# A change to a kernel

A Trainium2 kernel in Tile. Each change is traced through the code before it is run; then its result is given, and at the end why.

## The inputs

From the reference program:

~~~python
D_MODEL = 1024
BATCH = 1
SEQ = 128
DEPTH = 1
DEC_BATCH = 1
DEC_SEQ = 512
PAST_LEN = 256
GRID_W = 64
ML_HEADS = 4
ML_HEAD_DIM = D_MODEL // ML_HEADS
ML_WIDTH = ML_HEADS * ML_HEAD_DIM
DA_HEADS = 8
DA_HEAD_DIM = D_MODEL // (2 * DA_HEADS)
DA_V_DIM = 2 * DA_HEAD_DIM
DA_QK_WIDTH = 2 * DA_HEADS * DA_HEAD_DIM
DA_WIDTH = DA_HEADS * DA_V_DIM
D_FF = 2816
N_MOD = 9
N_GATE_COLS = 4 * ML_HEADS
CHUNK = 128
Q_BLOCK = 128
ROPE_BASE = 10000.0
EPS = 1e-6
IN_SIZES = (ML_WIDTH, ML_WIDTH, ML_WIDTH, ML_WIDTH, N_GATE_COLS,
            DA_QK_WIDTH, DA_QK_WIDTH, DA_WIDTH, D_MODEL, D_MODEL)
D_IN = 4 * ML_WIDTH + N_GATE_COLS + 2 * DA_QK_WIDTH + DA_WIDTH + 2 * D_MODEL
kernel_name = 'diffusion_hybrid_mlstm_diffattn_step'
~~~

The reference program's inputs, by name, type and shape:

~~~text
x_prompt: float32 [1, 128, 1024]
x_sample: float32 [1, 512, 1024]
c: float32 [1, 1024]
cache_k: float32 [1, 1, 256, 8, 2, 64]
cache_v: float32 [1, 1, 256, 8, 128]
state_C: float32 [1, 1, 2, 4, 256, 256]
state_n: float32 [1, 1, 2, 4, 256]
state_m: float32 [1, 1, 2, 4]
c_ctx: float32 [1024]
w_ada: float32 [1, 1024, 9216]
b_ada: float32 [1, 9216]
g_norm: float32 [1, 3, 1024]
ffn1_w1: float32 [1, 1024, 2816]
ffn1_w3: float32 [1, 1024, 2816]
ffn1_w2: float32 [1, 2816, 1024]
ffn2_w1: float32 [1, 1024, 2816]
ffn2_w3: float32 [1, 1024, 2816]
ffn2_w2: float32 [1, 2816, 1024]
w_in: float32 [1, 1024, 9232]
b_gate: float32 [1, 16]
g_qn: float32 [1, 64]
g_kn: float32 [1, 64]
lam_q1: float32 [1, 64]
lam_k1: float32 [1, 64]
lam_q2: float32 [1, 64]
lam_k2: float32 [1, 64]
g_sub: float32 [1, 128]
g_mh: float32 [1, 4, 256]
w_br_m: float32 [1, 1024, 1024]
w_br_d: float32 [1, 1024, 1024]
w_out: float32 [1, 1024, 1024]
~~~

## The kernel

This version passes the check below. Parts that the changes do not touch are left out, as marked.

~~~python
from contextlib import ExitStack, contextmanager
import concourse.bass as bass
import concourse.tile as tile
from concourse import mybir
from concourse._compat import with_exitstack
F32 = mybir.dt.float32
F32R = mybir.dt.float32r
BF16 = mybir.dt.bfloat16
AF = mybir.ActivationFunctionType
ALU = mybir.AluOpType
AX = mybir.AxisListType
PSUM = bass.MemoryType.PSUM
DRAM = bass.MemoryType.DRAM
D = 1024
F = 2816
NS = 512
NP = 128
T = NS + NP
HALF = T // 2
KT = D // 128
# ... lines 21 to 26 left out
def tile_trunk(ctx: ExitStack, tc: tile.TileContext, a: dict):
# ... lines 28 to 42 left out
    def act(*args, **kw):
        return placed(nc.scalar.activation(*args, **kw))
# ... lines 45 to 65 left out
    def natural_log_exp():
        tc.keep_in_program_order(nc.scalar.preload_act_table_set("natural_log_exp_and_others"))
    cp = ctx.enter_context(tc.tile_pool(name="const", bufs=1))
    rawp = ctx.enter_context(tc.tile_pool(name="raw", bufs=2))
    wp = ctx.enter_context(tc.tile_pool(name="wring", bufs=2))
    hp = ctx.enter_context(tc.tile_pool(name="hh", bufs=1))
    dp = ctx.enter_context(tc.tile_pool(name="scratch", bufs=1, space=DRAM))
    in_order = [True]
    def dma(out, in_):
        ins = nc.sync.dma_start(out=out, in_=in_)
        if in_order[0]:
            tc.keep_in_program_order(ins)
        return ins
    def load(pool, shape, src, **kw):
        t = pool.tile(shape, F32, **kw)
        dma(t, src)
        return t
    right = ExitStack()
    ntmp = right.enter_context(tc.tile_pool(name="ntmp", bufs=1, side="right"))
    def residual():
        stack = ExitStack()
        pool = stack.enter_context(tc.tile_pool(name="x1", bufs=1, side="right", reuse_waits="tile"))
# ... lines 88 to 108 left out
    def half(hf):
        return slice(hf * HALF, (hf + 1) * HALF)
    def load_raw(src):
        return load(rawp, [128, 2048], src, tag="raw", name="raw")
    def split_into(h, lo, src, raw=None):
        raw = load_raw(src) if raw is None else raw
# ... lines 115 to 117 left out
    def split_w(src, pool=None, tag="w", raw=None):
# ... lines 119 to 126 left out
    class Banks:
        def __init__(self, pool):
            self.pool, self.order = pool, list(range(8))
        def tile(self, shape, dtype, tag, name):
            i = self.order.pop(0)
            self.order.append(i)
            return self.pool.tile(shape, dtype, tag=f"b{i}", name=name)
# ... lines 134 to 137 left out
    def rstd_of(pool, ss, inv_n, shape, tag, bufs=1, ytag=None, ybufs=1):
# ... lines 139 to 174 left out
    def add_residual(x, ps, d, hf, gate):
        c0 = hf * HALF
        for s0, s1, j in SEGS[hf]:
            ins = stt(x[d][:, s0:s1], ps[:, s0 - c0 : s1 - c0], gate[:, d, j : j + 1], x[d][:, s0:s1], ALU.mult, ALU.add)
# ... lines 179 to 183 left out
    FIRST_GROUPS = ((0, 4), (4, 8), (8, FB))
    def acc_tile(psum):
        return psum.tile([128, 512], F32, tag="mm", name="ps_f")[:, :HALF]
    class Granule:
        def __init__(self, nk, fetch):
            self.nk, self.fetch = nk, fetch
        def load(self):
            self.raw = rawp.tile([128, 2048], F32, tag="raw", name="raw")[:, : 512 * self.nk].rearrange("p (k n) -> p k n", n=256)
            return self.fetch(self.raw)
        def two(self, pool, tag, n, bufs):
            return [pool.tile([128, n], F32R, tag=tag + c, name="w" + tag, bufs=bufs)[:, : n // 4 * self.nk] for c in "HL"]
        def parts(self, fp):
            nk, raw = self.nk, self.raw
            lo, hi = raw[:, :, 0:128], raw[:, :, 128:256]
            B, C = self.two(fp, "B", 1024, 2), self.two(fp, "C", 512, 3)
# ... lines 199 to 217 left out
    class Whole(Granule):
        def split(self, fp=None, t=None):
            flat = self.raw.rearrange("p k n -> p (k n)")
            n = 512 * self.nk
            if t is not None:
                pass
            elif fp is None:
                t = [((0, n, h),) for h in self.two(wp, "w", 2048, None)]
            else:
                B, C = ([fp.tile([128, m], F32R, tag=tag + c, name="w" + tag, bufs=b) for c in "HL"] for tag, m, b in (("B", 1024, 2), ("C", 512, 3)))
                t = [((0, 1024, B[i]), (1024, n, C[i])) for i in range(2)]
            for (c0, c1, lw) in t[1]:
                ((h0, h),) = [(p0, p) for p0, p1, p in t[0] if p0 <= c0 and c1 <= p1]
                h = h[:, c0 - h0 : c1 - h0]
                act(h, flat[:, c0:c1], AF.Copy)
                tt(vec, lw, flat[:, c0:c1], h.bitcast(F32), ALU.subtract)
            self.t = t
# ... lines 235 to 239 left out
    class Winograd:
        def operand_sums(self, pair):
# ... lines 242 to 245 left out
            places = {
# ... lines 247 to 283 left out
        def copy_of(self, p, tag, bufs=1):
# ... lines 285 to 287 left out
        def products(self, work, between, then=(), ahead=None, prepared=False, narrow=0):
# ... lines 289 to 294 left out
            if ahead is not None:
                with tc.issue_after(work[0][0].split_at):
                    work[1][0].parts(self.fp)
                with tc.issue_after(work[1][0].parts_at):
                    ahead()
            for i, (gr, A, done, used) in enumerate(work):
# ... lines 301 to 304 left out
                if i + 2 < n:
                    work[i + 2][0].load()
                elif then:
                    then[i + 2 - n].load()
                if not last and (i > 0 or ahead is None):
                    with tc.issue_after(gr.split_at):
                        work[i + 1][0].parts(self.fp)
# ... lines 312 to 316 left out
                act(Y, X, AF.Copy)
# ... lines 318 to 322 left out
                if not last:
                    work[i + 1][0].sums()
                elif then:
                    then[0].split()
# ... lines 327 to 350 left out
        def add(self, p, u):
            t = self.tmp.tile([128, HALF], F32, tag="nrt", name="t")
            tt(vec, t, p, u, ALU.add)
            return t
    class HalfStep(Winograd):
        def __init__(self, n, fp, tmp, psum, w1, w3, w2, summed):
            self.summed = summed
            self.fp, self.tmp, self.psum, self.w1, self.w3, self.w2 = fp, tmp, psum, w1, w3, w2
            hm = [hp.tile([128, 2, 2, 4, HALF], F32R, tag=t, name="hm") for t in ("hH", "hL")]
            self.part = {(0, 0): hm[0][:, 0], (1, 0): hm[0][:, 1], (1, 1): hm[1][:, 0], (0, 1): hm[1][:, 1]}
            self.g_dram = dp.tile([7, 128, 2, FB, HALF], F32, name=f"g_dram{n}")
            self.up = [
                Granule(4, lambda raw, src=src: dma(raw, src)) for b in range(1, FB) for src in (w1[b], w3[b])
# ... lines 364 to 372 left out
        def begin_gated(self, b):
            self.Q, n = (Q, 8) if b in self.summed else (PLAIN_Q, 4)
            self.SO = self.fp.tile([128, 8, HALF], F32, tag="SO", name="SO")[:, :n]
        def silu_tile(self, f, hf):
            return self.tmp.tile([128, HALF], F32, tag=("nsq", "nt")[f], name="s", bufs=2)
        def gate_plain(self, f, hf, p):
            s = self.silu_tile(f, hf)
            self.at_act = act(s, p[0], AF.Silu)
            tt(vec, self.SO[:, self.Q[f, hf]], p[1], s, ALU.mult)
        def store_g(self, SO, b):
            n = 4
            if b in self.summed:
                self.gated_sums(SO)
                n = 7
            for tag, c0, c1 in (("gA", 0, 4), ("gB", 4, 7)):
# ... lines 388 to 394 stand in the diff
        def gated_sums(self, SO):
            tt(vec, SO[:, S1], SO[:, A21], SO[:, A22], ALU.add)
            tt(vec, SO[:, S3], SO[:, A11], SO[:, A21], ALU.subtract)
            tt(vec, SO[:, S2], SO[:, S1], SO[:, A11], ALU.subtract)
            tt(vec, SO[:, S4], SO[:, A12], SO[:, S2], ALU.subtract)
        def up_done(self, b):
            box = {}
            def of_w1(f, hf, p, u):
                box[f, hf] = s = self.silu_tile(f, hf)
                if u is not None:
                    self.at_vec = tt(vec, s, p, u, ALU.add)
                    p = s
                act(s, p, AF.Silu)
            def of_w3(f, hf, p, u):
                if (f, hf) == (0, 0):
                    self.begin_gated(b)
                    box["SO"] = self.SO
                if u is not None:
                    p = self.add(p, u)
                self.at_vec = tt(vec, box["SO"][:, self.Q[f, hf]], p, box.pop((f, hf)), ALU.mult)
                if len(box) == 1:
                    self.store_g(box["SO"], b)
            return of_w1, of_w3
        def fetch_w2(self, b0, b1, j):
            def f(raw):
                n = b1 - b0
                for h in range(2):
                    ins = dma(raw[:, h * n : (h + 1) * n], self.w2[b0:b1, :, h, 256 * j : 256 * j + 256].rearrange("b p n -> p b n"))
                return ins.ins
# ... lines 424 to 429 left out
        def run_first(self, x, gate, final, between, ahead):
            work, up = self.work, self.ops
            down = {q: [Whole(b1 - b0, self.fetch_w2(b0, b1, j)) for j in range(4)] for q, (b0, b1) in enumerate(FIRST_GROUPS) if q != 1}
            at = [
# ... lines 434 to 437 left out
            def fetch(q, i, eng=nc.gpsimd):
                b0, b1 = FIRST_GROUPS[q]
                eng.dma_start(out=at[q][i][:, :, : b1 - b0].bitcast(F32), in_=self.g_dram[i, :, :, b0:b1, :])
            def moving(q, moves):
                return lambda i: fetch(q, moves[i]) if i in moves else None
            work[-1][3] = moving(0, {S1: 0, S2: 1, A12: 3, S3: 2})
            self.products(work, between, down[0][:2], ahead, prepared=True)
            x = x()
            def unit(q, j, f, hf):
# ... lines 447 to 449 left out
                for kh in range(2):
                    op = at[q][PLAIN_Q[kh, hf]]
                    for b in range(n):
                        w = [down[q][j].w(i, n * kh + b, f) for i in range(2)]
                        mm3(p, *w, op[:, 0, b], op[:, 1, b], kh + b == 0, kh == 1 and b == n - 1)
                self.at_vec = add_residual(x, p, 2 * j + f, hf, gate)
            def seven(j):
                def done(f, hf, p, u):
                    if u is not None:
                        p = self.add(p, u)
                    self.at_vec = add_residual(x, p, 2 * j + f, hf, gate)
                b0, b1 = FIRST_GROUPS[1]
                used = moving(2, {A11: 0, A12: 2, S3: 3} if j == 3 else {})
# ... lines 463 to 474 stand in the diff
                for hf in range(2):
                    between(len(work) + j, hf)
                    for f in range(2):
                        unit(0, j, f, hf)
                    if (j, hf) == (3, 0):
                        fetch(1, A12)
                        fetch(1, S3)
# ... lines 482 to 488 stand in the diff
            self.products(mid, between_seven, down[2][:2], prepared=True)
            for j in range(4):
# ... lines 491 to 497 stand in the diff
                        unit(2, j, f, hf)
                        final(2 * j + f, hf)
            for j in range(1, 4):
                for f in range(2):
                    unit(2, j, f, 1)
                    final(2 * j + f, 1)
        def run(self, x, gate, final, ahead, aside):
# ... lines 505 to 507 left out
            down = [Whole(n, self.fetch_w2(0, n, j)) for j in range(4)]
            up = self.ops
            at = [[up[i] for i in (A11, S1, S2, A12)], [up[i] for i in (S3, S4, A22)], None]
            def fetch(q, i, eng=nc.sync):
                b0, b1 = ((0, n), *GROUPS)[q]
                eng.dma_start(out=at[q][i][:, :, : b1 - b0].bitcast(F32), in_=self.g_dram[i, :, :, b0:b1, :])
            work = self.up_work()
            work[-1][3] = lambda i: {A11: lambda: fetch(0, 0), S1: lambda: fetch(0, 1), S2: lambda: fetch(0, 2), A12: lambda: fetch(0, 3)}.get(i, nothing)()
            def between(i, at):
                if (i, at) == (0, 1):
                    with tc.issue_after(work[1][0].split_at):
                        aside(i, at)
                else:
                    aside(i, at)
            self.products(work, between, down[:2], ahead)
            at[1] += [self.fp.tile([128, 2, 4, HALF], F32R, tag=tag, name="op") for tag in ("gA", "SO")] + at[0][:2]
            x = x()
            def down_done(q, j):
                def done(f, hf, p, u):
# ... lines 527 to 529 left out
                    add_residual(x, p, d, hf, gate)
# ... lines 531 to 535 left out
                return done, used
            last = [
                [Granule(b1 - b0, self.fetch_w2(b0, b1, j)), lambda i, q=q: at[q][i], *down_done(q, j)]
                for q, (b0, b1) in zip((1, 2), GROUPS) for j in range(4)
            ]
            at[2] = at[0][2:] + at[1][:5]
            moves = {A11: S2, S1: A12, S2: S3, A12: A22, S3: S4}
            for j in range(4):
# ... lines 544 to 549 stand in the diff
                    down[j + 1].split()
                else:
                    last[0][0].parts(self.fp)
                    last[0][0].sums()
                for hf in range(2):
                    for f in range(2):
                        p = acc_tile(self.psum)
                        for kh in range(2):
                            op = at[0][PLAIN_Q[kh, hf]]
                            for b in range(n):
                                w = [down[j].w(i, n * kh + b, f) for i in range(2)]
                                mm3(p, *w, op[:, 0, b], op[:, 1, b], kh + b == 0, kh == 1 and b == n - 1)
                        add_residual(x, p, 2 * j + f, hf, gate)
# ... lines 563 to 565 left out
            def load_last(load=last[3][0].load):
                with tc.issue_after(load()):
# ... lines 568 to 571 left out
    csil_dram = dp.tile([2, D], F32, name="csil_dram")
# ... lines 573 to 575 left out
    class Columns:
        def __init__(self, n):
            self.todo, self.then, self.next, self.left = list(range(n)), {}, [], [8] * (n // 8)
        def place(self, n, csil, load, ahead=2):
            self.n, self.csil, self.load, self.ahead = n, csil, load, ahead
            self.fetch()
# ... lines 582 to 585 left out
        def tile(self, behind=None):
            self.n -= 1
            n, (raw, junk) = self.todo.pop(0), self.next.pop(0)
            ct = 16 + n
            with ExitStack() as st:
                if behind is not None:
                    st.enter_context(tc.issue_after(behind.ins))
                for v in range(2):
                    placed(vec.tensor_tensor_reduce(
                        out=junk, in0=raw, in1=self.csil[:, v, :], op0=ALU.mult, op1=ALU.add, scale=1.0, scalar=0.0,
                        accum_out=mod[:, ct, v : v + 1],
                    ))
            self.fetch()
            m = n // 8
            self.left[m] -= 1
            if self.left[m] == 0:
                j = slice(16 + 8 * m, 24 + 8 * m)
                tt(vec, mod[:, j, :], mod[:, j, :], b_ada[:, j, None].to_broadcast([128, 8, 2]), ALU.add)
                if m in self.then:
                    self.then[m]()
    x_dram = dp.tile([128, KT, T], F32, name="x_dram")
    hh2 = []
    stats = []
    with ExitStack() as ph:
        fp = ph.enter_context(tc.tile_pool(name="ffn1", bufs=1))
        psum = Banks(ph.enter_context(tc.tile_pool(name="ps1", bufs=1, space=PSUM)))
        small = fp.tile([128, 768], F32, tag="gA", name="small")
# ... lines 613 to 617 left out
        natural_log_exp()
        hs = HalfStep(1, fp, ntmp, psum, a["w1a"], a["w3a"], a["w2a"], range(*FIRST_GROUPS[1]))
        class Opening:
# ... lines 621 to 623 left out
            def load(self, k):
                self.raw[k] = load(fp, [128, 2048], a["w_ada_k"][k], tag=("s1", "s2", "s4", "SO")[k % 4], name="raw_a")
# ... lines 626 to 635 left out
            def squares(self, hf, r):
                p, q = (
                    fp.tile([128, 1024], F32R, tag="B" + c, name="sq", bufs=2)[:, : 2 * HALF].bitcast(F32).rearrange("p (d n) -> p d n", d=2)
# ... lines 639 to 683 left out
            def columns(self, k):
# ... lines 685 to 691 left out
            def norm(self, hf, d):
                c0 = hf * HALF
# ... lines 694 to 703 left out
        raws = [rawp.tile([128, 2048], F32, tag="raw", name="raw") for _ in range(2)]
# ... lines 705 to 716 left out
        def step(ps, k, hf, between=None):
# ... lines 718 to 735 left out
        psum.order = [4, 5, 6]
# ... lines 737 to 760 left out
        psum.order = [0, 1, 2, 3, 4, 5, 6, 7]
        first = acc()
        psum.order = [4, 5, 6]
        for k in range(KT):
            def ahead(k=k):
                if k + 1 < KT:
                    start.columns(k + 1)
# ... lines 768 to 773 left out
                elif k % 2 == 0 and k + 2 < KT:
# ... lines 775 to 796 left out
        hs.work = hs.up_work()
        gated = [hs.work.pop(0)[2] for _ in range(2)]
# ... lines 799 to 802 left out
        psum.order = [4, 5, 6, 7, 0, 1, 2, 3]
        second = acc()
        w1 = [fp.tile([128, n], F32R, tag=tag, name="w" + tag, bufs=bufs) for tag, n, bufs in (("gA", 2048, 1), ("gB", 2048, 1))]
        for k in range(KT):
# ... lines 807 to 811 left out
            if k == 5:
                whole[0].split(t=[((0, 2048, w1[0]),), ((0, 2048, w1[1]),)])
# ... lines 814 to 817 left out
        end, at_act = start.at_vec, hs.at_act
# ... lines 819 to 821 left out
        def whole_units(w, gate, order):
            for f, hf in order:
# ... lines 824 to 826 left out
                gate(f, hf, p, None)
        whole_units(whole[0], gated[0], ((0, 1), (1, 1), (0, 0), (1, 0)))
        with tc.issue_after(end.ins), tc.issue_after(at_act.ins):
            third, fourth = hs.operand_sums(lambda r: x_all[:, 2 * r : 2 * r + 2, :])
        whole[1].split()
        hs.up[3].load()
        hs.store_g(hs.SO, 0)
        whole_units(whole[1], gated[1], ((0, 0), (1, 0), (0, 1), (1, 1)))
        with tc.issue_after(end.ins), tc.issue_after(at_act.ins):
            hs.work[0][0].parts(fp)
            hs.work[0][0].sums()
        columns = Columns(56)
        columns.then = {
# ... lines 840 to 842 left out
        def load_columns(src):
            raw = ada_p[0].tile([128, D], F32, tag="raw", name="raw_a", bufs=2)
            nc.gpsimd.dma_start(out=raw, in_=src)
            return raw, ada_p[1]
        ada = ExitStack()
        ada_p = []
        def begin_columns():
            with tc.issue_after(hs.work[1][0].split_at):
                fourth()
            x_stack.close()
            pool = ada.enter_context(tc.tile_pool(name="ada", bufs=1, side="right", reuse_waits="tile"))
            csil = pool.tile([128, 2, D], F32, name="csil")
            dma(csil, a["c_rows"].partition_broadcast(128))
# ... lines 856 to 869 stand in the diff
                    places.append(csil)
# ... lines 871 to 892 stand in the diff
        def to_mixing(d, hf):
            if not stats:
                stats.extend(Stats(box["l"], h, ntmp) for h in range(2))
            stats[hf].add(d)
            if d % 2:
                dma(x_dram[:, d - 1 : d + 1, half(hf)], box["x"][1][:, d - 1 : d + 1, half(hf)])
            if (d, hf) == (2, 1):
                hh2.extend(hh_tiles(hp))
                norm2(psum, 0)
        def norm2(psum, hf):
            rs = stats[hf].rstd(psum)
            xa, (hH, hL), shift = box["x"][1], hh2, m_of(3)
            for g in range(4):
                xs = xa[:, 2 * g : 2 * g + 2, half(hf)]
                tt(vec, xs, xs, rs[:, None, :].to_broadcast([128, 2, HALF]), ALU.mult)
# ... lines 908 to 915 left out
                ins = tt(vec, hL[:, 2 * g : 2 * g + 2, half(hf)], xs, hH[:, 2 * g : 2 * g + 2, half(hf)].bitcast(F32), ALU.subtract)
            return ins.ins
        class Now:
            def __getitem__(self, d):
                return box["l"][d]
        x = Now()
        hs.run_first(resid, half_m[:, 0], to_mixing, lambda i, at: modulation(i + 2, at), third)
    x_stack = box["x"][0]
# ... lines 924 to 941 left out
    def feat_unit(psum, w, mt, hf, evac, z=None):
        cs = half(hf)
        p = psum.tile([128, 512], F32, tag="mm", name="ps_p")
        p = p[:, :HALF]
# ... lines 946 to 953 left out
    class Fill:
# ... lines 955 to 959 left out
        def granule(self, src, units):
            self.q.append([src, units, None, None])
        def high(self, i):
            if i < len(self.q) and self.q[i][2] is None:
# ... lines 964 to 966 left out
                act(h, raw, AF.Copy)
                self.lows.append(lambda: tt(vec, lo, raw, h.bitcast(F32), ALU.subtract))
                return True
        def low(self):
            if self.lows:
                self.lows.pop(0)()
# ... lines 973 to 1004 left out
        def slot(self, least=1, weight=1.0):
# ... lines 1006 to 1014 left out
    def feat_units(psum, evac, z=None):
# ... lines 1016 to 1036 left out
    psum = att.enter_context(tc.tile_pool(name="ps2", bufs=5, space=PSUM))
# ... lines 1038 to 1040 left out
        raw = load(rawp, [128, KT, 128], a["w_g"], tag="raw", name="wg_raw")
# ... lines 1042 to 1056 left out
        for hf in range(2):
# ... lines 1058 to 1338 left out
    def load_columns_raw(src):
        t = rawp.tile([128, 2048], F32, tag="raw", name="raw_a")
# ... lines 1341 to 1359 left out
    def token(project):
        src, make = project
# ... lines 1362 to 1406 left out
    class Gates(Winograd):
# ... lines 1408 to 1414 left out
        def place_of_fourth(self):
            return self.fp.tile([128, 2, 4, HALF], F32R, tag="s6", name="S")
# ... lines 1417 to 1444 left out
    tok_group(psum, [(w_q, i, e_q) for i in (2, 3, 4)], lambda k: None)
# ... lines 1446 to 1451 left out
    tok_group(psum, [(w_k, i, e_k) for i in (2, 3, 4)], lambda k: None)
    for k in range(KT):
        for hf in range(2):
            gate_step(hf, k)
    G.work[1][0].load()
    def tables():
# ... lines 1458 to 1476 left out
        for nm, g in (("q", g_q), ("k", g_k)):
            A = qk.tile([128, 4, 64], F32, name="ropeA" + nm)
            B = qk.tile([128, 4, 64], F32, name="ropeB" + nm)
# ... lines 1480 to 1485 left out
    rope_p[0] = early.enter_context(tc.tile_pool(name="early", bufs=1, side="right", reuse_waits="tile"))
# ... lines 1487 to 1494 left out
    G.products(G.work, between, narrow=2)
# ... lines 1496 to 1498 left out
    ap = att.enter_context(tc.tile_pool(name="att", bufs=1, reuse_waits="tile"))
# ... lines 1500 to 1514 left out
    def aside(hd, qi, part):
        if hd == 0:
            for _ in range(ROWS.get((qi, part), 0)):
                next(rows, None)
        if part == 0:
            with written():
                fill.low()
        if part == 1 and hd == 1 and qi in (1, 2):
            gate_load(qi - 1)
        if part == 0 and hd == 1 and qi in (2, 3):
            gate_cols()
# ... lines 1526 to 1533 left out
    for hd in range(8):
# ... lines 1535 to 1565 left out
        if hd < 7:
            N = heads[hd + 1]
# ... lines 1568 to 1598 left out
    ada = ExitStack()
    ada_p = ada.enter_context(tc.tile_pool(name="ada2", bufs=1, side="right"))
    mp = ml.enter_context(tc.tile_pool(name="ml", bufs=1, reuse_waits="tile"))
    psum = ml.enter_context(tc.tile_pool(name="ps3", bufs=8, space=PSUM, reuse_waits="tile"))
    mask = load(mp, [128, 2, 128], a["mask"], name="mask")
    fill.pace(1.4, 1)
    class Memory:
        def __init__(self, h):
            self.h = h
        def load(self, fetch=nc.sync.dma_start):
            h = self.h
            self.P = mp.tile([128, 5, 2, 128], F32, tag="P", name="P", bufs=2)
            self.va = mp.tile([128, 5, 258], F32, tag="va", name="va", bufs=2)
            for d in range(2):
                fetch(
                    out=self.P[:, :, d, :], in_=nm_dram[32 * d + h].partition_broadcast(128).rearrange("p (c t) -> p c t", c=5)
                )
            fetch(out=self.va[:, :, 0:256], in_=v_dram[h])
            vec.memset(self.va[:, :, 256:257], 1.0)
            vec.memset(self.va[:, :, 257:258], 0.0)
            for d in range(2):
                tt(vec, self.P[:, :, d, :], self.P[:, :, d, :], mask[:, d, None, :].to_broadcast([128, 5, 128]), ALU.add)
            self.ktok = mp.tile([128, 5, 256], F32, tag="ktok", name="mktok", bufs=2)
            self.hs = mp.tile([128, 5, 256], F32, tag="hs", name="hs", bufs=2)
# ... lines 1623 to 1639 left out
        def cell(self, i, d, accumulate, inter, update):
# ... lines 1641 to 1648 left out
            if inter:
# ... lines 1650 to 1653 left out
                num = mp.tile([128, 258], F32, tag="num", name="num", bufs=3)
                act(num, p2, AF.Copy, scale=cols[:, i, 2, hd : hd + 1])
                tt(vec, num, p1, num, ALU.add)
            if update:
                wv_ = mp.tile([128, 258], F32, tag="wv", name="wv", bufs=2)
                act(wv_, va[:, i, :], AF.Copy, scale=cols[:, i, 1, hd : hd + 1])
                if inter:
                    new = mp.tile([128, 2, 258], F32, tag=f"C{d}", name="C", bufs=2)
                else:
                    new = mp.tile([128, 2, 258], F32, tag="N", name="Cn", bufs=1)
                for dt in range(2):
# ... lines 1665 to 1669 left out
                    else:
                        act(new[:, dt, :], p3, AF.Copy)
# ... lines 1672 to 1675 left out
            den = mp.tile([128, 1], F32, tag="den", name="den", bufs=4)
            ts(den, num[:, 256:257], cols[:, i, 3, hd : hd + 1], ALU.max)
            stt(den, num[:, 256:257], -1.0, den, ALU.mult, ALU.max)
            self.at_vec = vec.reciprocal(den, den)
            if accumulate:
                stt(hs[:, i, :], num[:, 0:256], den, hs[:, i, :], ALU.mult, ALU.add)
            else:
                act(hs[:, i, :], num[:, 0:256], AF.Copy, scale=den)
        def gate(self):
            h = self.h
            self.so = load(mp, [128, 2, T], o_dram[:, 2 * h : 2 * h + 2, :], tag="so", name="so")
            act(self.so, self.so, AF.Ln, bias=1.0)
            act(self.so, self.so, AF.Exp, scale=-1.0)
            self.g = load(mp, [128, 256], a["g_mh"][h].partition_broadcast(128), tag="g_mh", name="g_mh")
        def stats(self):
            ss = mp.tile([128, 5], F32, tag="hss", name="hss")
            for i in range(5):
                junk = mp.tile([128, 256], F32, tag="hjunk", name="hjunk")
                act(junk, self.hs[:, i, :], AF.Square, accum_out=ss[:, i : i + 1])
            self.rs = rstd_of(mp, ss, 1.0 / 256, [128, 5], "hs")
        def finish(self, i):
            hs, so = self.hs, self.so
# ... lines 1698 to 1702 left out
            tt(vec, so[:, :, tok], p[:, 0:256].rearrange("p (a b) -> p a b", a=2), so[:, :, tok], ALU.mult)
            if self.h == 3:
                for dt in range(2):
                    z = zHL[6 + dt]
                    act(z[0][:, tok], so[:, dt, tok], AF.Copy)
                    tt(vec, z[1][:, tok], so[:, dt, tok], z[0][:, tok].bitcast(F32), ALU.subtract)
            elif i == 4:
                nc.sync.dma_start(out=zT_dram[:, 2 * self.h : 2 * self.h + 2, :], in_=so)
    def split_part(src, dst):
        act(dst[:, 0], src, AF.Copy)
        tt(vec, dst[:, 1], src, dst[:, 0].bitcast(F32), ALU.subtract)
        return dst[:, 0], dst[:, 1]
    aHL = []
    def attended():
        k = len(aHL)
        if k % 3 == 0:
            attended.raw = load(rawp, [128, min(3, KT - k), T], aT_dram[:, k : min(k + 3, KT), :], tag="raw", name="a_raw")
        if k < 4:
            t = in_pools["k"].tile([128, 2, T], F32R, tag=f"k{k}", name="aHL")
        else:
            tag = ("ktok", "P", "va", "hs")[k - 4]
            t = mp.tile([128, 2, T], F32R, tag=tag, name="aHL", bufs=2)
        aHL.append(split_part(attended.raw[:, k % 3], t))
    mem = [Memory(h) for h in range(4)]
    in_order[0] = True
    mem[0].load(dma)
    mem[0].load_c()
# ... lines 1730 to 1736 stand in the diff
        mem[0].prep(i)
        fill.slot(0, 0.5)
    for h in range(4):
        m = mem[h]
        later = [[] for _ in range(10)]
        if h < 3:
            mem[h + 1].load()
# ... lines 1744 to 1748 left out
        if h == 3:
            for k in range(KT):
                later[2 + k].append(attended)
        later[9].append(m.gate)
        steps = [(s, 0, s >= 2, True, s < 3) if d == 0 else (3 - s, 1, s >= 2, True, s < 3) for s in range(4) for d in range(2)]
        steps += [(4, d, d == 1, False, True) for d in range(2)]
        for n, (st, then) in enumerate(zip(steps, later)):
# ... lines 1756 to 1762 stand in the diff
            fill.slot(0)
        m.stats()
    fill.drain()
    y1 = pairs("q", "y1")
    zH, zL = hh_tiles(hp)
    zHL = [(zH[:, k], zL[:, k]) for k in range(KT)]
# ... lines 1769 to 1775 stand in the diff
        def f(p, mt, hf):
            t = gate_of(gd_dram, g, mt, hf, pool=mp, tag=("ktok", "P", "va", "hs")[g], bufs=2)
            tt(vec, y1[g][:, mt, half(hf)], p, t, ALU.mult)
        return f
    for g in range(4):
        fill.granule(a["w_brd"][g], feat_units(psum, d_evac(g), aHL))
    for i in range(5):
        fill.one()
        mem[3].finish(i)
    for k in range(6):
        if k % 3 == 0:
# ... lines 1787 to 1799 stand in the diff
    x_pairs = [pair("k", i, "x") for i in range(2)]
    def load_columns_pair(src):
        raw = pair("k", 2, "raw_a").rearrange("p a t -> p (a t)")[:, :D]
        nc.gpsimd.dma_start(out=raw, in_=src)
# ... lines 1804 to 1810 stand in the diff
            def f(p, mt, hf):
                cs = half(hf)
                t = gp.tile([128, HALF], F32, tag="ym", name="ym", bufs=3)
                tt(vec, t, p, gate_of(gm_dram, g, mt, hf, pool=gp, tag="sig", bufs=2), ALU.mult)
                tt(vec, t, t, y1[g][:, mt, cs], ALU.add)
                d = 2 * g + mt
                act(yH[:, d, cs], t, AF.Copy)
                tt(vec, yL[:, d, cs], t, yH[:, d, cs].bitcast(F32), ALU.subtract)
# ... lines 1819 to 1821 left out
        for g in range(2):
            nc.sync.dma_start(out=x_pairs[g], in_=x_dram[:, 2 * g : 2 * g + 2, :])
        while fill.q:
            fill.units(2)
            if columns.n:
                columns.tile()
                if not columns.n:
                    x_pairs += [pair("k", i, "x") for i in range(2, 4)]
                    for g in range(2, 4):
                        nc.sync.dma_start(out=x_pairs[g], in_=x_dram[:, 2 * g : 2 * g + 2, :])
    ada.close()
    x = [x_pairs[d // 2][:, d % 2, :] for d in range(KT)]
    fp = out.enter_context(tc.tile_pool(name="out", bufs=1))
# ... lines 1835 to 1842 left out
    W.append(split_w(a["w_out"][2], fp, "w2"))
    raw = load_raw(a["w_out"][3])
    t = [in_pools["q"].tile([128, 1024], F32R, tag=f"q{i}", name="wo") for i in range(4)]
    for i in range(2):
        r = raw[:, i * 1024 : (i + 1) * 1024]
        act(t[i], r, AF.Copy)
# ... lines 1849 to 1851 left out
    hs = HalfStep(2, None, tmp, psum, a["w1b"], a["w3b"], a["w2b"], range(GROUPS[0][0], FB))
    st = [Stats(x, hf, tmp) for hf in range(2)]
    x2_dram = dp.tile([128, KT, T], F32, name="x2_dram")
    def out_units(hf):
        def evac(p, mt, hf):
            d = 2 * g + mt
            add_residual(x, p, d, hf, m5)
            nc.sync.dma_start(out=x2_dram[:, d, half(hf)], in_=x[d][:, half(hf)])
# ... lines 1860 to 1865 left out
    def normed(hf):
        if hf == 0:
            natural_log_exp()
        rs = st[hf].rstd(psum)
        c0 = hf * HALF
        shift = m_of(6)
        for g in range(4):
            xs = x_pairs[g][:, :, half(hf)]
            tt(vec, xs, xs, rs[:, None, :].to_broadcast([128, 2, HALF]), ALU.mult)
            for d in (2 * g, 2 * g + 1):
                for s0, s1, j in SEGS[hf]:
                    xd, sc, sh = x[d][:, s0:s1], scale[:, 2, d, j : j + 1], shift[:, d, j : j + 1]
                    act(hs.hh(d, hf)[0][:, s0 - c0 : s1 - c0], xd, AF.Identity, scale=sc, bias=sh)
# ... lines 1879 to 1884 left out
    for hf in range(2):
        out_units(hf)
    W = [split_w(src) for src in (a["w1b"][0], a["w3b"][0])]
    out.close()
    queries_of.close()
    hs.fp = ctx.enter_context(tc.tile_pool(name="ffn2", bufs=1, reuse_waits="tile"))
# ... lines 1891 to 1905 left out
                hs.plain(ps[f, i], W[i], f, 1, k)
    for f in range(2):
        hs.gate_plain(f, 1, (ps[f, 0], ps[f, 1]))
    third, fourth = hs.operand_sums(lambda r: x_pairs[r])
    SO = hs.SO
    places = []
    def load_columns_pair(src):
# ... lines 1913 to 1918 stand in the diff
            hs.store_g(SO, 0)
        elif (i, at) == (1, 1):
            places.extend(pair("k", j, n).rearrange("p a t -> p (a t)")[:, :D] for j, n in ((0, "csil"), (1, "csil"), (3, "junk")))
            for v in range(2):
                nc.sync.dma_start(out=places[v], in_=csil_dram[v].partition_broadcast(128))
            columns.place(8, Two(places[:2]), load_columns_pair, 1)
        elif at and 3 <= i < 3 + 15 and i % 2 == 1:
# ... lines 1926 to 1933 stand in the diff
    hs.run(
        residual_pairs, half_m[:, 1], lambda d, hf: nc.sync.dma_start(out=a["y"][:, d, half(hf)], in_=x[d][:, half(hf)]),
        third, aside,
    )
_OUTS = {
    "y": (128, 8, 640), "new_k": (128, 1024), "new_v": (128, 1024),
    "new_c": (2, 4, 128, 2, 258), "new_m": (2, 4, 1),
}
def lay_out(inputs):
# ... lines 1943 to 1946 left out
    def cols(w):
        return w.reshape(8, 128, w.shape[1] // 256, 256).transpose(2, 1, 0, 3)
    def rows(w):
        return w.reshape(w.shape[0] // 256, 2, 128, 1024).transpose(0, 2, 1, 3)
    x = np.concatenate([i["x_sample"][0], i["x_prompt"][0]], 0)
    o["x"] = x.T.reshape(8, 128, 640).transpose(1, 0, 2)
# ... lines 1953 to 1961 left out
    o["b_ada"] = i["b_ada"][0].reshape(72, 128).T
# ... lines 1963 to 1965 left out
    o["w_ada_c"] = wa[:, 2048:].T.reshape(28, 2, 128, 1024).transpose(0, 2, 1, 3)
# ... lines 1967 to 1971 left out
    at = 0
    for n, width in (("mq", 1024), ("mk", 1024), ("mv", 1024), ("mo", 1024), ("g", 16), ("dq", 1024), ("dk", 1024), ("dv", 1024), ("gm", 1024), ("gd", 1024)):
        s = w[:, at : at + width]
        at += width
# ... lines 1976 to 2049 left out
~~~

## The check

Each version is built for the chip and then run in the instruction-level simulator with its race detector on. The run must end, and the outputs must be finite and agree with the reference within bounds. A version can fail by a data race, a semaphore race, a deadlock, NaN or inf, wrong values, a read of memory that it has not written, or a refusal by the build. The simulator fills memory that was never written with NaN and refuses most reads of bytes that still belong to an earlier tile. Tile gives a tile its slot at its first write; tiles of one tag take their slots in the order in which the code first writes them, while other ready work may be reordered; a deadlock over slots is found when the kernel is built. The race detector takes semaphore waits and drains, with what follows from them, as order. Queue order serves between TensorE's matmuls and transposes, except in the row-tile case below; on another engine it does not order a compute instruction's write after an earlier compute instruction's read, whatever the distance. It also counts as data races, when nothing orders them, two engines on one PSUM bank and 32-partition quadrant, reads included; two matmuls from different row tiles of one tiling mode into one bank and quadrant; and two Pool instructions in which different Q7 cores both read or both write the same 16 partitions, the cores being counted from each operand's start partition. A wait on an engine's compute instruction covers its earlier compute instructions. Most reads of SBUF or PSUM bytes last written under another tensor's name are refused, padding included.

## Change 1, to the kernel above

~~~diff
--- before.py
+++ after.py
@@ -388,7 +388,7 @@
                 if c0 < n:
                     g = self.fp.tile([128, 2048 if c0 else 2560], F32R, tag=tag, name="g")
                     g = g[:, : 2 * (c1 - c0) * HALF].rearrange("p (v s n) -> p v s n", v=2, s=c1 - c0)
-                    act(g[:, 0], SO[:, c0:c1], AF.Copy)
+                    self.at_act = act(g[:, 0], SO[:, c0:c1], AF.Copy)
                     tt(vec, g[:, 1], SO[:, c0:c1], g[:, 0].bitcast(F32), ALU.subtract)
                     for i in range(2):
                         nc.sync.dma_start(out=self.g_dram[c0:c1, :, i, b, :].rearrange("s p n -> p s n"), in_=g[:, i].bitcast(F32))
@@ -463,12 +463,13 @@
                 return [Granule(b1 - b0, self.fetch_w2(b0, b1, j)), lambda i: at[1][i], done, used]
             mid = [seven(j) for j in range(4)]
             for j in range(4):
-                loaded = (down[0][j + 2] if j < 2 else mid[j - 2][0]).load()
+                loaded = self.loaded = (down[0][j + 2] if j < 2 else mid[j - 2][0]).load()
                 if 0 < j:
                     with tc.issue_after(loaded):
                         fetch(1, (A11, S1, S2)[j - 1], nc.sync)
                 if j < 3:
-                    down[0][j + 1].split()
+                    with tc.issue_after(self.at_act.ins):
+                        down[0][j + 1].split()
                 else:
                     mid[0][0].parts(self.fp)
                     mid[0][0].sums()
@@ -482,7 +483,7 @@
             fetch(1, A22)
             fetch(1, S4)
             def between_seven(i, hf):
-                if (i, hf) == (2, 0):
+                if (i, hf) == (3, 0):
                     at[2][1] = self.fp.tile([128, 2, 3, HALF], F32R, tag="gA", name="op")
                     fetch(2, 1)
                 between(len(work) + 4 + i, hf)
@@ -491,7 +492,8 @@
                 if j < 2:
                     down[2][j + 2].load()
                 if j < 3:
-                    down[2][j + 1].split(self.fp if j < 2 else None)
+                    with tc.issue_after(self.at_vec.ins):
+                        down[2][j + 1].split(self.fp if j < 2 else None)
                 for hf in range(1 if j else 2):
                     between(len(work) + 8 + j, hf)
                     for f in range(2):
@@ -544,6 +546,7 @@
                 ahead = down[j + 2] if j < 2 else last[j - 2][0]
                 loaded = ahead.load()
                 with tc.issue_after(loaded):
+                    aside(len(work) + j, 0)
                     for i in ((A11, S1), (S2, A12), (S3,), ())[j]:
                         fetch(1, i)
                 if j < 3:
@@ -856,14 +859,19 @@
             act(csil, csil, AF.Silu)
             nc.sync.dma_start(out=csil_dram, in_=csil[0:1])
             ada_p.extend((pool, pool.tile([128, D], BF16, name="junk")))
-            columns.place(11, csil, load_columns)
+            columns.place(10, csil, load_columns)
         box = {}
         places = []
+        def reload_x(g):
+            dma(box["x"][1][:, 2 * g : 2 * g + 2, :], a["x"][:, 2 * g : 2 * g + 2, :])
         def modulation(i, at):
+            if at == 0 and 20 <= i < 23:
+                with tc.issue_after(hs.loaded):
+                    reload_x(i - 19)
             if i < 20:
                 if (i, at) == (2, 1):
                     begin_columns()
-                if at and (3 <= i < 18 and not (6 <= i < 14 and i % 2)):
+                if at and i in (3, 4, 5, 7, 9, 11, 14, 15, 16, 17):
                     columns.tile(hs.at_vec)
                 elif at and i == 18:
                     csil = fp.tile([128, 2, D], F32, tag="gB", name="csil")
@@ -871,22 +879,23 @@
                     dma(csil, csil_dram.partition_broadcast(128))
                     ada.close()
                     box["x"] = residual()
-                    for hf in range(2):
-                        dma(box["x"][1][:, :, half(hf)], a["x"][:, :, half(hf)])
+                    reload_x(0)
             elif at or i < 24:
                 if (i, at) == (20, 0):
-                    natural_log_exp()
+                    with tc.issue_after(hs.at_act.ins):
+                        natural_log_exp()
                     g = fp.tile([128, 2 * 4 * HALF], F32, tag="SO", name="ada")
-                    raws = [g[:, i * D : (i + 1) * D] for i in range(2)]
+                    raws = [t[:, i * D : (i + 1) * D] for t in (g, fp.tile([128, 2 * 4 * HALF], F32, tag="gA", name="ada")) for i in range(2)]
+                    raws.insert(0, raws.pop())
                     junk = g[:, 2 * D :].bitcast(BF16)
                     def load_columns(src):
                         raws.append(raws.pop(0))
                         nc.gpsimd.dma_start(out=raws[0], in_=src)
                         return raws[0], junk
-                    columns.place(13, places[0], load_columns)
+                    columns.place(14, places[0], load_columns, 4)
                 for _ in range(TILES.get((i, at), 0)):
                     columns.tile(hs.at_vec)
-        TILES = {(20, 1): 1, (21, 0): 1, (21, 1): 2, (22, 0): 1, (22, 1): 2, (23, 0): 1, (23, 1): 1, (24, 1): 1, (25, 1): 1, (26, 1): 1, (28, 1): 1}
+        TILES = {(20, 1): 1, (21, 0): 1, (21, 1): 2, (22, 0): 1, (22, 1): 2, (23, 0): 2, (23, 1): 1, (24, 1): 1, (25, 1): 1, (26, 1): 1, (28, 1): 1}
         def resid():
             box["l"] = [box["x"][1][:, d, :] for d in range(KT)]
             return box["l"]
@@ -1730,7 +1739,7 @@
     csil2 = ada_p.tile([128, 2, D], F32, name="csil")
     dma(csil2, csil_dram.partition_broadcast(128))
     in_order[0] = False
-    columns.place(18, csil2, load_columns_raw, 1)
+    columns.place(12, csil2, load_columns_raw, 1)
     with written():
         fill.units(2)
     for i in range(5):
@@ -1756,7 +1765,7 @@
             if st[0] == 4 and st[1] == 0 and h < 3:
                 mem[h + 1].load_c()
             m.cell(*st)
-            if n in ((3, 6, 8), (1, 3, 6, 8), (1, 4, 7), ())[h]:
+            if n in ((3, 5, 7, 8), (1, 3, 6, 8), (1, 3, 5, 7), ())[h]:
                 columns.tile(m.at_vec)
             for f in then:
                 f()
@@ -1769,7 +1778,8 @@
     sig = [None]
     def gate_of(src, g, mt, hf, **kw):
         if (mt, hf) == (0, 0):
-            sig[0] = load(shape=[128, 2, T], src=src[:, 2 * g : 2 * g + 2, :], name="sig", **kw)
+            sig[0] = kw.pop("pool").tile([128, 2, T], F32, name="sig", **kw)
+            nc.sync.dma_start(out=sig[0], in_=src[:, 2 * g : 2 * g + 2, :])
             act(sig[0], sig[0], AF.Sigmoid)
         return sig[0][:, mt, half(hf)]
     def d_evac(g):
@@ -1787,13 +1797,19 @@
             raw = load(rawp, [128, 3, T], zT_dram[:, k : k + 3, :], tag="raw", name="z_raw")
         act(zH[:, k], raw[:, k % 3], AF.Copy)
         tt(vec, zL[:, k], raw[:, k % 3], zH[:, k].bitcast(F32), ALU.subtract)
+    def load_columns_so(src):
+        t = mp.tile([128, 2, T], F32, tag="so", name="raw_a").rearrange("p a t -> p (a t)")[:, :D]
+        nc.gpsimd.dma_start(out=t, in_=src)
+        return t, junk
+    junk = mp.tile([128, 2, 258], F32, tag="N", name="junk", bufs=1).rearrange("p a n -> p (a n)")[:, : D // 2].bitcast(BF16)
+    columns.place(6, csil2, load_columns_so, 1)
     while fill.q:
         fill.one()
         if columns.n:
             columns.tile()
     ml.close()
     mix.close()
-    psum = Banks(ctx.enter_context(tc.tile_pool(name="ps4", bufs=1, space=PSUM)))
+    psum = Banks(ctx.enter_context(tc.tile_pool(name="ps4", bufs=1, space=PSUM, reuse_waits="tile")))
     tmp = ctx.enter_context(tc.tile_pool(name="tmp", bufs=1))
     out = ExitStack()
     zp = out.enter_context(tc.tile_pool(name="yy", bufs=1))
@@ -1804,7 +1820,7 @@
         return raw, junk
     junk = pair("k", 3, "junk").rearrange("p a t -> p (a t)")[:, :D]
     columns.place(6, csil2, load_columns_pair, 1)
-    with tc.tile_pool(name="gate", bufs=1) as gp:
+    with tc.tile_pool(name="gate", bufs=1, reuse_waits="tile") as gp:
         yH, yL = hh_tiles(zp)
         yHL = [(yH[:, k], yL[:, k]) for k in range(KT)]
         def m_evac(g):
@@ -1913,6 +1929,8 @@
         raw = pair("k", 2, "raw_a").rearrange("p a t -> p (a t)")[:, :D]
         nc.gpsimd.dma_start(out=raw, in_=src)
         return raw, places[2]
+    def reload_x2(g):
+        nc.sync.dma_start(out=x_pairs[g], in_=x2_dram[:, 2 * g : 2 * g + 2, :])
     def aside(i, at):
         if (i, at) == (0, 1):
             fourth()
@@ -1926,8 +1944,9 @@
             columns.tile(hs.at_vec)
         elif (i, at) == (18, 1):
             x_pairs[:] = pairs("k", "x")
-            for g in range(4):
-                nc.sync.dma_start(out=x_pairs[g], in_=x2_dram[:, 2 * g : 2 * g + 2, :])
+            reload_x2(0)
+        elif at == 0 and 20 <= i < 23:
+            reload_x2(i - 19)
     def residual_pairs():
         x[:] = [x_pairs[d // 2][:, d % 2, :] for d in range(KT)]
         return x
~~~

### Trace

1. The diff, hunk by hunk.
 - `store_g` keeps `self.at_act`.
 - `run_first` j loop: `self.loaded` is stored, and `down[0][j+1].split()` goes behind `at_act`.
 - `between_seven`: the `gA` operand tile and `fetch(2, 1)` move from i=2 to i=3.
 - Last loop: `down[2][j+1].split` goes behind `at_vec`.
 - `run`: `aside(len(work) + j, 0)` is called.
 - `modulation`: 11/13 columns become 10/14, x is reloaded in four pairs, four raw places lie over tags `SO` and `gA`, ahead is 4, and `natural_log_exp` sits behind `at_act`.
 - Memory phase: 18 columns become 12, with new tile steps; then 6 more use tags `so` and `N`.
 - `gate_of` uses a plain sync DMA.
 - `ps4` and `gate` get `reuse_waits="tile"`.
 - x2 is reloaded by pairs.

2. Do the column counts still sum to `Columns(56)`? Old: 11+13+18+6+8 = 56. New: 10+14+12+6+6+8 = 56. The tuple (3,4,5,7,9,11,14,15,16,17) has 10 entries. `TILES` sums 1+1+2+1+2+2+1+1+1+1+1 = 14. The memory steps give 4+4+4+0 = 12. The `while fill.q` loop drained 18-10 = 8 before, so it has at least 8 trips and serves 6. Every `place` therefore starts with nothing outstanding.

3. Are modulation values ready on time? The eighth column (gate of the first half step) falls at i=15, before the first `add_residual` at i=20. Column 24 falls at (28,1), as before, and `norm2` first runs at `to_mixing(2, 1)`, in the loop after it. The total after the memory phase rises from 34 to 36 and is 42 after the fill loop in both.

4. The new ring. The comprehension gives [g0,g1,h0,h1]; `raws.insert(0, raws.pop())` gives [h1,g0,g1,h0]. Each load rotates first, so loads go to g0,g1,h0,h1,g0... With ahead 4, the fifth load comes after the first `tile()` and lands in g0, whose read precedes it in code; Tile orders that WAR. Each place is 1024 floats, so two fill 2048 of 2560. Junk is g[2048:2560], 512 floats = 1024 bf16, disjoint from the places. The fetch body is left out, but `place(self, n, csil, load, ahead=2)` takes the depth as a parameter, and 1 and 2 are already used.

5. Does `gA` clash with the operand tile? Fourteen loads put k=2,3,6,7,10,11 in gA. The twelfth column is consumed at: 1 by (20,1), 2 (21,0), 4, 5, 7, 9 (23,0), 10, 11 (24,1), 12 (25,1). The `gA` operand is first written at `between_seven(3, 0)`, which is modulation index 27. The last ada read is at 25, earlier in code, so the slot comes free without a cycle. Before it, `gA` held block 10's g tile, whose readers are its subtraction and its two stores; these do not depend on the ring. The places list for `at` is left out, but an `at[1]` operand in `gA` could not have been released at the old (2,0), since all four middle granules read all of `at[1]`. Operand 1 of group 2 is first needed in `unit(2, 0, ...)`, after i=3.

6. The x reload. (18,1) writes pair 0. `between(len(work)+j, 0)` for j=0,1,2 gives i=20,21,22, hence `reload_x(1..3)`. `len(work)` is 18 there: 20 items less the two popped, agreeing with the (20,0) branch and (28,1) key. Unit j uses d=2j, 2j+1: j=0 reads pair 0, j=1 reads pair 1 (written at j=0), j=3 reads pair 3 (written at j=2). All eight columns of x are written before reading. `hs.loaded` is assigned just above in the same iteration and is what `tc.issue_after(loaded)` already takes. Do the later pairs respect old readers of the memory? All four go on the sync queue through `dma`, and each write's wait is taken by that sequencer before issue.

7. The x2 reload. In `run` all 20 items remain, so `aside(20,0)`, `(21,0)`, `(22,0)` write pairs 1, 2, 3; (23,0) matches no branch. Unit j's residual uses pair j, written at j-1. Tags k0..k3 previously held csil, csil, raw and junk, last read at i=17, since odd 3..17 gives 8 columns. `residual_pairs` only builds slices, so its earlier call reads nothing.

8. Added edges: can one point backwards? `at_act` after the last store is block 10's copy, earlier in code than `down[0][1].split()` and the table preload. It needs SO and the free `gA`, neither waiting on the split. It also holds the preload behind the Silu calls of the blocks. `at_vec` before `down[2][1].split` is the last middle `add_residual`; its matmuls need middle weights only. Both edges follow code order on one engine and demand no slot from a later tile. `hs.at_act` saved in the local `at_act` is taken before `store_g(hs.SO, 0)`, so the overwrite does not reach it.

9. `load_columns_so`: tag `so` is [128,2,640] = 1280 floats, cut to 1024. Its earlier holder is `mem[3].so`, last used in `mem[3].finish(4)`, before this place. Each new tile waits for the previous column's reduce; ahead is 1, and `tile()` computes before it fetches. Junk: [128,2,258] gives 516 floats, cut to 512, bitcast to 1024 bf16; tag `N` held `Cn`, whose uses ended with the cells. A BF16 junk already serves this instruction. The name `junk` is rebound only after the loop, and loads are eager.

10. `gate_of`: `kw.pop("pool").tile` is evaluated before `**kw` is expanded, so `pool` is not passed twice. The DMA writes all of `sig` before the Sigmoid reads it. Without forced order, Tile still tracks the DRAM and slot dependencies.

11. `ps4` with tile-wise waits: each `b{i}` tile is one bank and follows whichever ps3 bank it covers; `ps3` already carries the option in PSUM. The `gate` pool's tiles (sig, ym) are written whole or in single pieces. The rawp ring has fewer column tiles in flight during h=3, which lessens slot pressure.

12. Weighing. No count, slot order or first write is broken. The riskiest access is the DMA into the `gA` half of the ring beside the later operand tile; it is closed by `if (i, hf) == (3, 0):`, which follows the twelfth column at (25,1). What remains is the unseen `Columns.fetch` at depth 4 and slot effects of unprinted lines. The forecast is a pass.

Verdict before the run: it passes the check (chance of passing: 81 in 100).

### Result

The version passed the check. It also gave the right result on a Trainium2 chip.

## Why change 1 passed

A near version deadlocked:

~~~text
DeadlockException: Deadlock detected!
Tile op_4036 (needed by I-4037, InstDMACopy from kernel.py::440) is waiting for a slot of tag 'gA' of pool 'ffn1' (bufs=1); all of that tag's slots are held by ada_3197.
Tile raw_4658 (needed by I-4659, InstDMACopy from kernel.py::75) is waiting for a slot of tag 'raw' (without tag= or offset=, a tile's tag is its name) of pool 'raw' (bufs=2); all of that tag's slots are held by raw_4178, raw_4283.
If the tiles on a line above must be live at the same time, raise bufs= for their tag or give some of them another tag.
  line 2056, in kernel: build(nc, {k: v.shape for k, v in o.items()})
[cut]
~~~

From that version to this one (the hunks that bear on the fault; 12 others are left out):

~~~diff
--- before.py
+++ after.py
@@ -882,4 +887,5 @@
                     g = fp.tile([128, 2 * 4 * HALF], F32, tag="SO", name="ada")
                     raws = [t[:, i * D : (i + 1) * D] for t in (g, fp.tile([128, 2 * 4 * HALF], F32, tag="gA", name="ada")) for i in range(2)]
+                    raws.insert(0, raws.pop())
                     junk = g[:, 2 * D :].bitcast(BF16)
                     def load_columns(src):
@@ -890,5 +896,5 @@
                 for _ in range(TILES.get((i, at), 0)):
                     columns.tile(hs.at_vec)
-        TILES = {(20, 1): 1, (21, 0): 1, (21, 1): 2, (22, 0): 1, (22, 1): 2, (23, 0): 2, (23, 1): 1, (24, 1): 1, (25, 1): 1, (26, 1): 1, (27, 0): 1}
+        TILES = {(20, 1): 1, (21, 0): 1, (21, 1): 2, (22, 0): 1, (22, 1): 2, (23, 0): 2, (23, 1): 1, (24, 1): 1, (25, 1): 1, (26, 1): 1, (28, 1): 1}
         def resid():
             box["l"] = [box["x"][1][:, d, :] for d in range(KT)]
~~~

The easiest place to break is tag `gA` of pool `ffn1` (bufs=1). The ada tile must be finished before `at[2][1]` takes the slot at `between_seven(3, 0)`, modulation index 27, where the operand is fetched before `between(...)` is called.

The line that keeps this right is `raws.insert(0, raws.pop())`. Since `load_columns` rotates first, the 14 loads go g0, g1, h0, h1 and repeat. Loads 3, 4, 7, 8, 11 and 12 lie in `gA`, and the twelfth column is computed at (25, 1). The last two lie in `SO`.

The near version lacks the line. Its order is g1, h0, h1, g0, so loads 2, 3, 6, 7, 10, 11 and 14 lie in `gA`. Its fourteenth column is listed at (27, 0), which `elif at or i < 24:` never lets run, so that load is read only by the first `columns.tile` of the memory phase, after the operand's fetch in code. `op_4036` then waits for a slot held by `ada_3197`, as the message says, while that tile's last reader comes later. Moving that column to (28, 1) alone would not help (not run). The wait of `raw_4658` is likely a knock-on.

The rule that a tile gets its slot at its first write, in code order within a tag, comes from the check's description. The wait of `op_4036` for the slot held by `ada_3197` is the message's; the late reader is read off the code.

The trace in hindsight. Steps 4 and 5 decided it: the order [h1,g0,g1,h0], the `gA` loads and the twelfth column at (25,1) recount correctly.
Step 12 is false in "it is closed by `if (i, hf) == (3, 0):`". No hunk shown between the near version and this one changes that line, and the near version deadlocked; the old (2, 0) is index 26, already past (25, 1). The closing line is `raws.insert(0, raws.pop())`.
The sums 56, 14, 36 and 42 hold.
Step 4 rested on the unprinted `fetch` at depth 4, step 5 on the left-out `at` list and step 11 on unseen pool placement. The pass settles these for the checker; the correct run on the chip agrees.

To carry over. When a ring of load places spans two single-slot tags, list which load lands in which tag after the rotation, and check that the last one in the tag reused first is read, in code order, before the next tile's first write.
